# A change to a kernel

A Trainium2 kernel in raw Bass. Each change is traced through the code before it is run; then its result is given, and at the end why.

## The inputs

From the reference program:

~~~python
D_MODEL = 2048
BATCH = 1
SEQ = 512
DEPTH = 1
HEAD_DIM = D_MODEL // 16
A_HEADS = 6
A_KV_HEADS = 2
A_GROUP = A_HEADS // A_KV_HEADS
A_WINDOW = 128
B_HEADS = 6
B_PATTERNS = ((128, 1), (512, 4), (2048, 16))
M_HEADS = 4
MEM_LEN = 256
BLOCK = 128
REL_BUCKETS = 32
REL_MAX_EXACT = 16
REL_MAX_DISTANCE = 2048
D_FF = 5632
CONV_WIDTH = 3
EPS = 1e-6
NEG = -1e30
A_Q = A_HEADS * HEAD_DIM
A_KV = A_KV_HEADS * HEAD_DIM
B_W = B_HEADS * HEAD_DIM
M_W = M_HEADS * HEAD_DIM
MIX_WIDTH = A_Q + B_W + M_W
IN_COLS = A_Q + 2 * A_KV + 3 * B_W + M_W
REL_HEADS = A_HEADS + B_HEADS
kernel_name = "hybrid_swa_sink_dilated_mem_convffn"
_drawn_inputs = setup_inputs
def setup_inputs(seed: int = 0) -> dict:
    key = jax.random.key(seed)
    ks = jax.random.split(key, 20)
    f32 = jnp.float32
    def nrm(k, shape, scale):
        return jax.random.normal(k, shape, f32) * scale
    def gain(k, shape):
        return 1.0 + 0.05 * jax.random.normal(k, shape, f32)
    return {
        "x": nrm(ks[0], (BATCH, SEQ, D_MODEL), 1.0),
        "mem": nrm(ks[1], (BATCH, MEM_LEN, D_MODEL), 1.0),
        "rel_bias": nrm(ks[2], (REL_BUCKETS, REL_HEADS), 0.2),
        "g_mix_pre": gain(ks[3], (DEPTH, D_MODEL)),
        "w_in": nrm(ks[4], (DEPTH, D_MODEL, IN_COLS), D_MODEL ** -0.5),
        "a_sinks": nrm(ks[5], (DEPTH, A_HEADS), 0.5),
        "g_mem": gain(ks[6], (DEPTH, D_MODEL)),
        "w_mem_kv": nrm(ks[7], (DEPTH, D_MODEL, 2 * M_W), D_MODEL ** -0.5),
        "g_out": gain(ks[8], (DEPTH, MIX_WIDTH)),
        "w_out": nrm(ks[9], (DEPTH, MIX_WIDTH, D_MODEL), MIX_WIDTH ** -0.5),
        "g_mix_post": gain(ks[10], (DEPTH, D_MODEL)),
        "g_ffn_pre": gain(ks[11], (DEPTH, D_MODEL)),
        "w_up": nrm(ks[12], (DEPTH, D_MODEL, 2 * D_FF), D_MODEL ** -0.5),
        "conv_w": nrm(ks[13], (DEPTH, CONV_WIDTH, 2 * D_FF), CONV_WIDTH ** -0.5),
        "conv_b": nrm(ks[14], (DEPTH, 2 * D_FF), 0.01),
        "w_down": nrm(ks[15], (DEPTH, D_FF, D_MODEL), D_FF ** -0.5),
        "g_ffn_post": gain(ks[16], (DEPTH, D_MODEL)),
    }
def setup_inputs(seed=0):
    import zlib
    import numpy as np
    out = dict(_drawn_inputs(seed))
    spreads = {}
    factors = {'a_sinks': 8.0, 'conv_b': 6.922}
    for name, (base, spread) in spreads.items():
        noise = np.random.default_rng([zlib.crc32(name.encode()), seed]).standard_normal(out[name].shape)
        drawn = base * np.exp(spread * noise) if base else spread * noise
        out[name] = __import__('jax').numpy.asarray(drawn.astype(out[name].dtype))
    for name, factor in factors.items():
        out[name] = (out[name] * factor).astype(out[name].dtype)
    return out
~~~

## The kernel

This version passes the check below. Parts that the changes do not touch are left out, as marked.

~~~python
import math
from contextlib import ExitStack
import numpy as np
import concourse.bass as bass
from concourse import mybir
F32 = mybir.dt.float32
F32R = mybir.dt.float32r
BF16 = mybir.dt.bfloat16
ACT = mybir.ActivationFunctionType
ALU = mybir.AluOpType
AX = mybir.AxisListType
P = 128
D = 2048
S = 512
MEM = 256
HD = 128
TT = S // P
KT = D // P
MT = MEM // P
A_HEADS, A_KV, B_HEADS, M_HEADS = 6, 2, 6, 4
# ... lines 21 to 31 left out
FF = 5632
# ... lines 33 to 39 left out
BLK = 512
UNIT = 2048
QTR = UNIT // 4
RLEN = 640
U_MEM = 0
U_V = U_MEM + 8
U_STRIPS = U_MEM + 4
U_KA = U_V + 8
# ... lines 48 to 54 left out
HALF_S = S // 2
# ... lines 56 to 65 left out
HALF_ORDER = ([(d, half) for d in range(LAST) for half in range(2)]
              + [(d, half) for half in range(2) for d in range(LAST, N_STEP)])
# ... lines 68 to 165 left out
STEP_AT, LONE = step_of_slot()
SLOT_NORM_M = 4 * U_OUT + N_STEPS - LONE - 1
ACC_MEM, ACC_V, ACC_PAIR = 0, 4, 12
N_ACC1 = ACC_PAIR + 24
TURN_H = ((0, 1, 2, 3, 4, 5, 6, 7), (0, 1, 4, 5, 2, 3, 6, 7))
TURN_MEM, TURN_MK, TURN_X, TURN_O = 0, 16, 18, 34
def turned_in(u, r):
    if u == U_OUT - 1 and r > 0:
        return r - 1
    return {U_OUT: 4 + r, U_OUT + 1: 8 + r}.get(u)
def turn_hi_count(n):
    return n + 1 if n < TURN_MK else n + 1 - (TURN_X - TURN_MK)
NB_MEM, NB_X, NB_A, NB_B, NB_M, NB_Y = 0, 1, 2, 3, 4, 5
NB_F = NB_Y + 2 * TT
N_BATCH = NB_F + TT
SQ_MEM, SQ_X, SQ_A, SQ_B, SQ_M = 2, 5, 9, 13, 17
# ... lines 182 to 188 stand in the diff
                                 ("M", SLOT_NORM_M, 0)):
        for i in range(TT + 1):
            out.setdefault(first + i * stride, []).append((group, i if i < TT else None))
    return out
NORM_AT = norm_slots()
NORM = {"A": (NB_A, SQ_X, 0, A_HEADS, N_A), "B": (NB_B, SQ_A, A_HEADS, B_HEADS, N_A + N_B),
        "M": (NB_M, SQ_B, A_HEADS + B_HEADS, M_HEADS, N_TASKS)}
SQUARES = ([("y", c, t) for c in range(2) for t in range(TT)]
           + [("y", 2, 0), ("y", 2, 1), ("y", 3, 0), ("y", 3, 1), ("x", 0, 0), ("x", 0, 1), ("x", 1, 0),
              ("x", 1, 1), ("y", 2, 2), ("y", 2, 3), ("y", 3, 2), ("y", 3, 3), ("x", 2, 0), ("x", 2, 1),
              ("x", 3, 0), ("x", 3, 1)])
YX_NORMS = (("y", 0), ("y", 1), ("x", 0), ("x", 1), ("y", 2), ("y", 3), ("x", 2), ("x", 3))
def out_unit(u):
    v = u - U_SPLIT
    if v < 0:
        return (u - U_OUT) // 4, (u - U_OUT) % 4, range(TT)
    return 2 + v % 8 // 4, v % 4, range(v // 8 * 2, v // 8 * 2 + 2)
def y_index(c, t):
    return 4 * c + t if c < 2 else 8 + 4 * (t // 2) + 2 * (c - 2) + t % 2
def y_ring(c, t):
    return t if c < 2 else 2 * (c - 2) + t % 2
def yx_square(what, a, b):
    return SQ_M + SQUARES.index((what, a, b))
def yx_batch(what, t):
    return NB_Y + YX_NORMS.index((what, t))
def ssq_col(n):
    if n >= SQ_M:
# ... lines 216 to 223 stand in the diff
        nonlocal count
        count += 1
        out.append(("acc", count))
    for c in range(2):
        before_last()
        out.append(("unit", U_MEM + 4 * c + 4))
    for first, chunks in ((U_V, 2), (U_KA, 0), (U_OUT, 2)):
        for c in range(chunks):
            for _ in range(3):
                before_last()
            out.append(("unit", first + 4 * c + 4))
        for u in range(U_KA, U_OUT, 2) if first == U_KA else ():
            before_last()
            out.append(("unit", u + 2))
    for i in range(4):
        before_last()
# ... lines 240 to 242 left out
def acc_evacuated(u, r):
# ... lines 244 to 247 left out
    if u < U_V:
        if (u - U_MEM) % 4 == 3 and r % 2 == 1:
            return ACC_MEM + 2 * ((u - U_MEM) // 4) + r // 2
    elif u < U_KA:
        if (u - U_V) % 4 == 3:
            return ACC_V + 4 * ((u - U_V) // 4) + r
    elif u < U_OUT:
# ... lines 255 to 257 left out
def bias_tables():
    dist = (S - 1) - np.arange(RLEN)
    onehot = np.zeros((REL_BUCKETS + 2, RLEN), np.float32)
    for y, d in enumerate(dist):
# ... lines 262 to 269 left out
        c = sum(1 for w, s in B_PATTERNS if d >= 0 and d % s == 0 and d // s <= w // s)
# ... lines 271 to 275 left out
def build(nc, x, mem, rel_bias, g_mix_pre, w_in, a_sinks, g_mem, w_mem_kv, g_out, w_out,
# ... lines 277 to 281 left out
    w_mem_d = w_mem_kv.rearrange("l d n -> (l d) n")
# ... lines 283 to 288 left out
    with ExitStack() as ctx:
# ... lines 290 to 294 left out
        def sem(name):
            return ctx.enter_context(nc.semaphore(name))
        ident = sb("ident", [P, P])
        gains = sb("gains", [P, 4, KT])
# ... lines 299 to 301 left out
        junk = sb("junk", [P, D], BF16)
# ... lines 303 to 312 left out
        raw = sb("raw", [P, 2, UNIT])
# ... lines 314 to 324 left out
        (d_tok, f1) = overlay(("d_tok", [P, 4096], F32R), ("f1", [P, TT, 2, BLK], F32))
        tokens = sb("tokens", [P, TT * D])
        (mem_tok, hot, rel, stage, gain_stage, rsum) = overlay(
            ("mem_tok", [P, MT, D], F32), ("hot", [REL_BUCKETS + 2, RLEN], F32),
# ... lines 329 to 331 left out
        (x1_back_at,) = overlay(("x1_back_at", [P, TT, D], F32))
# ... lines 333 to 335 left out
        (g_f, late) = overlay(("g_f", [P, D], F32), ("late", [P, 6144], F32R))
        act_lo = sb("act_lo", [P, KT, S], F32R)
        (m_hi, m_lo) = overlay(("m_hi", [P, KT, MEM], F32R), ("m_lo", [P, KT, MEM], F32R))
# ... lines 339 to 342 left out
        resid = sb("resid", [P, TT, D])
        *quarters, snaps = overlay(*[(f"q{i}", [P, QK, 2 * P], F32) for i in range(4)],
                                   ("snaps", [P, 3, 2, HALF_S], F32))
        (_, g_row) = overlay(gap("skip_q", 24), ("g_row", [P, D], F32))
        (f0, _, d_snap) = overlay(("f0", [P, TT, 2, BLK], F32), gap("skip_raw", 16), ("d_snap", [P, 1536], F32R))
# ... lines 348 to 356 left out
        qk = tokens[:, TT * 1024:].rearrange("p (c s) -> p c s", s=S)
        scrap = probs[:, :, :].rearrange("p a b -> p (a b)").bitcast(BF16)[:, 0:D]
        mk_tok = probs_t
        both = (a11_both, a12_both, s2_both, s1_both, s3_both, s4_both, a22_both)
        lefts = tuple((x[:, 0, :, :], x[:, 1, :, :]) for x in both)
        kept_p = [snaps[:, f, :, :].rearrange("p h n -> p (h n)") for f in range(2)]
        kept_u2 = (snaps[:, 2, :, :].rearrange("p h n -> p (h n)"), junk32[:, :])
        raw_q = [raw[:, i, :].rearrange("p (k n) -> p k n", n=2 * P) for i in range(2)]
        hp_raw = raw[:, :, :].rearrange("p s (h n) -> p (s h) n", h=2)
        ring = [ctx.enter_context(nc.psum_tensor(f"ring{i}", [P, BLK], F32)) for i in range(4)]
        side = [ctx.enter_context(nc.psum_tensor(f"side{i}", [P, BLK], F32)) for i in range(4)]
        score_ps, turn_ps, value_ps = side[0:2], side[2], side[3]
        reversed_bias = nc.dram_tensor("reversed_bias", [A_HEADS + B_HEADS, RLEN], F32)
        copies = nc.dram_tensor("copies", [A_HEADS + B_HEADS, P, RLEN], F32)
        x1_d = nc.dram_tensor("x1_d", [TT, P, D], F32)
        sa_d = nc.dram_tensor("sa_d", [N_PAIRS, P, SA_OPS, HALF_S], F32)
# ... lines 373 to 379 stand in the diff
        strip_a_in, strip_b_in = sem("strip_a_in"), sem("strip_b_in")
        x_again, g_in, out_done = sem("x_again"), sem("g_in"), sem("out_done")
        b_in = {n: [sem(f"b{n}_in{i}") for i in range(2)] for n in ("11", "21", "12", "22")}
        early_in = [sem(f"early_in{i}") for i in range(3)]
        x1_out = [sem(f"x1_out{t}") for t in range(TT)]
        a_out = [sem(f"a_out{f}") for f in range(2)]
        s_out = [sem(f"s_out{i}") for i in range(3)]
        stage_in = [sem(f"stage_in{i}") for i in range(9)]
        down_in = [sem(f"down_in{i}") for i in range(4)]
        t3_out = [sem(f"t3_out{i}") for i in range(4)]
        mean_ready, diag_ready, row_added, row_kept = (sem("mean_ready"), sem("diag_ready"), sem("row_added"),
                                                       sem("row_kept"))
        x1_back, g_f_in = sem("x1_back"), sem("g_f_in")
        hi_done, lo_done, unit_used = sem("hi_done"), sem("lo_done"), sem("unit_used")
        acc_ready, acc_copied, acc_free = sem("acc_ready"), sem("acc_copied"), sem("acc_free")
        ident_ready = sem("ident_ready")
# ... lines 396 to 404 left out
        turned, turn_hi, turn_free = sem("turned"), sem("turn_hi"), sem("turn_free")
# ... lines 406 to 459 left out
        def h_t(half, k0, n):
            return x_tok[:, 2 * half:2 * half + 2, k0 * P:(k0 + n) * P].rearrange("p t (k n) -> p k t n", n=P)
# ... lines 462 to 500 left out
        def seg(d, i, n=1):
            return raw_slots[d % 4][:, i * BLK:(i + n) * BLK]
        def blocks_in(d):
            return down_in[d % 4], sum(32 if k < 2 * N_PAIRS else 48 for k in range(d % 4, d + 1, 4))
# ... lines 505 to 510 left out
        def half_width(e):
            return BLK if HALF_ORDER[e][1] and e >= 4 * N_PAIRS else 2 * BLK
        def half_source(e):
            d, half = HALF_ORDER[e]
            return seg(d, 2 * half, half_width(e) // BLK)
        def half_at(e):
            if e >= N_RING:
                first = 2 * BLK * (e - N_RING)
                return [late[:, at:at + BLK] for at in (first, first + BLK)]
# ... lines 520 to 531 left out
        def left_op(kind, p, op, m):
            slot = p % SA_SLOTS if kind == "A" else p % SB_SLOTS
            cols = slice(op * HALF_S + m * P, op * HALF_S + (m + 1) * P)
            return [x[:, cols] for x in left_at(kind, slot)]
        def stage_at(i):
# ... lines 537 to 540 left out
            elif where < 8:
# ... lines 542 to 545 left out
        def stage_sem(i):
            where = ITEMS[i][5]
            return stage_in[where], 16 * sum(1 for item in ITEMS[:i + 1] if item[5] == where)
        bank_x, bank_y, bank_v, bank_w = side[0:2], ring[2:4], ring[0:2], side[2:4]
        def f_at(n, m, what):
            row, col = int(what[0]) - 1, int(what[1]) - 1
            return (f0, f1)[n][:, m + 2 * row, col, :]
# ... lines 553 to 561 left out
        def _(sp):
            def rows(w, first, count, cols):
                return w[first:first + count * P, cols].rearrange("(k p) n -> p k n", p=P)
            def strips(u):
                h = u - U_STRIPS
                if h == 0:
                    sp.wait_ge(bias_copied, 2)
                    sp.dma_start(reversed_bias[:, :], rsum[:, :]).then_inc(bias_out, 16)
                if h == 1:
                    sp.wait_ge(bias_out, 16)
                if 1 <= h < A_HEADS + B_HEADS:
                    for head in (0, 1) if h == 1 else (h,):
                        sp.dma_start(copies[head], bass.AP(tensor=reversed_bias, offset=head * RLEN,
                                                           ap=[[0, P], [1, RLEN]])).then_inc(copied, 16)
                h = u - U_STRIPS - (A_HEADS + B_HEADS)
                if 0 <= h < A_HEADS + B_HEADS:
                    if h == 0:
                        sp.wait_ge(copied, 16 * (A_HEADS + B_HEADS))
                    dst, near = (strip_a[:, h, :], 2 * P) if h < A_HEADS else (strip_b[:, h - A_HEADS, :], S)
                    src = bass.AP(tensor=copies, offset=h * P * RLEN + S - near + P - 1,
                                  ap=[[RLEN - 1, P], [1, near]])
                    sp.dma_start(dst, src).then_inc(strip_a_in if h < A_HEADS else strip_b_in, 16)
            def load(u, src, n, part=slice(None)):
                if u >= 2:
                    sp.wait_ge(lo_done, 4 * (u - 1))
                sp.dma_start(raw[:, u % 2, :].rearrange("p (k n) -> p k n", n=n)[:, :, part],
# ... lines 588 to 593 stand in the diff
            def load_x(t):
                sp.dma_start(x_tok[:, t, :], x_d[:, t, :]).then_inc(x_in[t], 16)
            def small_loads():
                for i, g in ((1, g_mix_pre), (2, g_out), (3, g_ffn_pre)):
                    sp.dma_start(gain_stage[:, i, :], gain_row(g)).then_inc(gain_in, 16)
                sp.dma_start(hot[:, :], onehot[:, :]).then_inc(bias_in, 16)
                sp.dma_start(rel[0:REL_BUCKETS, :], rel_bias[:, :]).then_inc(bias_in, 16)
                sp.dma_start(rel[REL_BUCKETS:, :], users[:, :]).then_inc(bias_in, 16)
                for i in range(3):
                    sp.dma_start(stage[0:2 * FT, i, :], conv_w_d[i]).then_inc(conv_in, 16)
# ... lines 604 to 614 stand in the diff
                    load_x(u - 2)
            for u in range(U_V, U_KA):
                c, kk = (u - U_V) // 4, (u - U_V) % 4
                half = A_KV * HD
                if c == 0:
                    load(u, rows(w_in_d, kk * 4 * P, 4, slice(COL_VA, COL_VA + half)), BLK, slice(0, half))
                    load(u, rows(w_in_d, kk * 4 * P, 4, slice(COL_VB, COL_VB + half)), BLK, slice(half, BLK))
                else:
                    load(u, rows(w_in_d, kk * 4 * P, 4, slice(COL_VB + half, COL_VB + half + BLK)), BLK)
            def pair(u, col):
                for kh in range(2):
                    load(u + kh, rows(w_in_d, kh * 8 * P, 8, slice(col, col + 2 * P)), 2 * P)
            pair(U_KA, COL_KA)
            for i in range(3):
                pair(U_QA + 2 * i, COL_QA + 2 * i * P)
            for i in range(3):
                pair(U_B + 4 * i, COL_KB + 2 * i * P)
# ... lines 632 to 641 left out
            for u in range(U_OUT, U_FFN):
                c, kk, _ = out_unit(u)
# ... lines 644 to 651 left out
                load(u, rows(w_out_d, kk * 4 * P, 4, slice(c * BLK, (c + 1) * BLK)), BLK)
            def load_early(i, name, at):
                col, row = (FF if name[1] == "2" else 0), int(name[0]) - 1
                sp.dma_start(early[at][:, :, :], b_quarters[row][:, :, (1 - i // 2) * 2 * P + col:
# ... lines 656 to 662 left out
            sp.wait_ge(lo_done, 4 * (U_FFN - 1))
            load_b("22", 0, b22_at)
            sp.wait_ge(lo_done, 4 * U_FFN)
# ... lines 666 to 686 left out
            def load_down(d):
                v, p = pass_pair(d)
                k1, k2 = slice(2 * p * P, (2 * p + 1) * P), slice((2 * p + 1) * P, (2 * p + 2) * P)
                n1, n2 = [slice(h * D // 2 + v % 2 * BLK, h * D // 2 + v % 2 * BLK + BLK) for h in range(2)]
# ... lines 691 to 707 left out
            def load_item(i):
# ... lines 709 to 712 left out
                elif where < 4:
                    sp.wait_ge(*t_ready(CHUNKS - 1, "T4"))
                    sp.wait_ge(hp_lo_done, place(CHUNKS - 1, P5, 1) + 1)
                elif where < 8:
# ... lines 717 to 768 left out
            for w in range(first_load, H_DOWN + N_DOWN - 8):
# ... lines 770 to 789 left out
                if w == b1 + 2 * 8 + 1:
                    sp.wait_ge(hp_used, w + 1)
                    sp.dma_start(g_f[:, :], g_ffn_post.to_broadcast([P, D])).then_inc(g_f_in, 16)
# ... lines 793 to 801 left out
        def _(pool):
# ... lines 803 to 806 left out
            for c in range(PAIRED[0], CHUNKS):
# ... lines 808 to 811 left out
                pool.wait_ge(*b_landed("22", c))
                pool.wait_ge(t1_in, 16 * (c - PAIRED[0] + 1))
                pool.dma_start(b12_at[:, :, :].rearrange("p k n -> p (k n)"),
                               raw[:, 0, :], accum_op=ALU.add).then_inc(t3_in, 16)
                pool.wait_ge(hp_lo_done, place(c, P6, 1) + 1)
                pool.wait_ge(*b_landed("21", c))
                pool.dma_start(raw[:, 1, :], b21_at(c)[:, :, :].rearrange("p k n -> p (k n)"),
                               accum_op=ALU.add).then_inc(t4_in, 16)
        @block.scalar
        def _(act):
            def square(src, width, n):
                if n > 0:
                    act.wait_ge(squared, n)
                act.activation(junk[:, 0:width], src, ACT.Square,
                               accum_out=ssq[:, ssq_col(n):ssq_col(n) + 1]).then_inc(squared, 1)
            def take_root(b, n=TT):
                act.wait_ge(ms_ready, b + 1)
# ... lines 829 to 836 stand in the diff
                               ACT.Copy).then_inc(hi_done, 1)
            def turn_to_hi(n, dst, gain):
                act.wait_ge(turned, n + 1)
                act.activation(dst, turn_bank(n)[:, 0:dst.shape[-1]], ACT.Copy,
                               scale=gain).then_inc(turn_hi, 1)
            def copy_acc(n):
                wait_complete(act, n)
                src, scale = ring[n % 4], 1.0
                if n < ACC_V:
                    c, t = n // 2, n % 2
                    dst, scale = (mk_tok, mv)[c][:, t, :], rstd[:, NB_MEM, t:t + 1]
                    act.wait_ge(rstd_ready, NB_MEM + 1)
                elif n < ACC_PAIR:
                    c, t = (n - ACC_V) // 4, n % 4
                    if n == ACC_V:
                        act.wait_ge(turned, TURN_X + KT)
                    dst = v_tok[:, t, c * BLK:(c + 1) * BLK]
# ... lines 854 to 892 left out
            def y_square(c, t):
                wait_complete(act, N_ACC1 + y_index(c, t))
                square(ring[y_ring(c, t)][:, :], BLK, yx_square("y", c, t))
            def x1_square(t, half):
                act.wait_ge(x1_ready, 2 * t + half + 1)
                square(resid[:, t, half * D // 2:(half + 1) * D // 2], D // 2, yx_square("x", t, half))
            def scale_h(t, cols):
                b = yx_batch("x", t)
                act.wait_ge(rstd_ready, b + 1)
                act.activation(x_tok[:, t, cols], resid[:, t, cols], ACT.Copy,
                               scale=rstd[:, b, 0:1]).then_inc(h_scaled_act, 1)
            def h_from_psum(half, pair):
                m = 8 * half + TURN_H[half].index(pair)
                act.wait_ge(h_turned, m + 1)
                for k in (2 * pair, 2 * pair + 1):
                    act.activation(x_tok[:, 2 * half:2 * half + 2, k * P:(k + 1) * P],
                                   side[m % 4][:, k % 2 * HALF_S:(k % 2 + 1) * HALF_S]
                                   .rearrange("p (t n) -> p t n", t=2),
                                   ACT.Copy, scale=gains[:, 3, k:k + 1]).then_inc(h_ready, 1)
# ... lines 912 to 931 left out
                    take_root(yx_batch("x", 0), 1)
                if v == 10 and r in (1, 2):
                    x1_square(1, r - 1)
                if (v, r) == (11, 0):
                    take_root(yx_batch("x", 1), 1)
                if v == 12 and r < 2:
                    y_square(2, 2 + r)
                if (v, r) == (12, 3):
                    for pair in range(4):
                        h_from_psum(0, pair)
                if (v, r) == (13, 3):
                    h_to_hi(OP_A11, 0)
                    h_to_hi(OP_A11, 1)
                if (v, r) == (14, 3):
                    h_to_hi(OP_A12, 0)
                    h_to_hi(OP_A12, 1)
# ... lines 948 to 957 stand in the diff
                    if u < U_MEM + 3 and r < 2:
                        for k in range(4 * (u + 1) + 2 * r, 4 * (u + 1) + 2 * r + 2):
                            turn_to_hi(TURN_MEM + k, m_hi[:, k, :], gains[:, 0, k:k + 1])
                    if (u, r) in SQUARE_AT:
                        what, t = SQUARE_AT[u, r]
                        if what == "mem":
                            for landed in mem_in:
                                act.wait_ge(landed, 16)
                            square(mem_tok[:, t, :], D, t)
                        else:
                            act.wait_ge(x_in[t], 16)
                            square(x_tok[:, t, :], D, SQ_MEM + t)
                    if (u, r) == (U_MEM + 3, 0):
                        take_root(NB_MEM, MT)
                    if (u, r) == (U_MEM + 5, 0):
                        take_root(NB_X)
# ... lines 974 to 984 left out
                    if 0 <= k < KT:
                        turn_to_hi(TURN_X + k, act_hi[:, k, :], gains[:, 1, k:k + 1])
# ... lines 987 to 991 left out
                    if k is not None:
                        turn_to_hi(TURN_O + k, act_hi[:, k, :], gains[:, 2, k:k + 1])
# ... lines 994 to 997 left out
                if u == U_OUT - 1:
                    copy_acc(N_ACC1 - 1)
                    for k in (3,):
                        turn_to_hi(TURN_O + k, act_hi[:, k, :], gains[:, 2, k:k + 1])
                if u == U_OUT + 2:
                    for k in range(12, KT):
                        turn_to_hi(TURN_O + k, act_hi[:, k, :], gains[:, 2, k:k + 1])
                    act.dma_start(g_row[:, :], g_mix_post.to_broadcast([P, D])).then_inc(g_in, 16)
                    act.dma_start(resid[:, :, :], x_d).then_inc(x_again, 16)
            def hp_to_hi(h):
# ... lines 1008 to 1014 left out
                elif p == FROM_B11:
                    act.wait_ge(*b_landed("11", c))
                elif p == FROM_B21:
                    act.wait_ge(*b_landed("21", c))
                elif p == FROM_B22:
# ... lines 1020 to 1024 left out
            def half_to_hi(e):
                d, half = HALF_ORDER[e]
# ... lines 1027 to 1030 left out
                act.wait_ge(block_sum, block_sum_count(d, "T3" if d < 2 * N_PAIRS else "T2" if half == 0 else "T4"))
# ... lines 1032 to 1044 left out
            def f_square(n, t):
# ... lines 1046 to 1050 left out
                act.activation(junk[:, 0:2 * BLK].rearrange("p (h c) -> p h c", h=2), f_row(n, t), ACT.Square,
# ... lines 1052 to 1066 left out
            scale_h(3, slice(D // 2, D))
# ... lines 1068 to 1095 left out
            def snap_paired(c, i, f):
# ... lines 1097 to 1103 left out
                elif i == 1:
                    if not first:
                        act.wait_ge(c21_folded, folds(c - 1, f))
                    elif f:
# ... lines 1108 to 1111 left out
                elif i == 2:
# ... lines 1113 to 1119 left out
            def snap(c, i, f):
                if i < 3:
# ... lines 1122 to 1124 left out
                    elif c > 0:
# ... lines 1126 to 1135 left out
            def sum_to_hi(op, batch=None):
# ... lines 1137 to 1139 left out
                elif op == OP_S1:
                    act.wait_ge(sum_ready, 3)
                    src = s1_val
                elif op == OP_S3:
# ... lines 1144 to 1146 left out
                elif op == OP_S4:
# ... lines 1148 to 1152 left out
                k = slice(0, QK) if batch is None else slice(4 * batch, 4 * batch + 4)
# ... lines 1154 to 1219 left out
            def row_root(t):
                act.wait_ge(mean_ready, t + 1)
                act.wait_ge(f_squared, TT + t + 1)
                act.activation(root[:, NB_F + t, 0:1], ssq_f[:, t, 1:2], ACT.Sqrt, bias=mean0[:, t:t + 1],
                               scale=1.0 / D).then_inc(root_ready, 1)
# ... lines 1225 to 1245 left out
        def _(dve):
# ... lines 1247 to 1252 left out
            def split_lo(u, r):
                s = u % 2
                dve.wait_ge(hi_done, 4 * u + r + 1)
                q = slice(r * QTR, (r + 1) * QTR)
                dve.tensor_tensor(w_lo[:, s, q], raw[:, s, q], w_hi[:, s, q].bitcast(F32),
                                  ALU.subtract).then_inc(lo_done, 1)
            def total(dst, a, b):
                dve.tensor_tensor(dst, a, b, ALU.add).then_inc(t_done, 1)
            def make_t(c, name):
# ... lines 1262 to 1269 left out
                elif name == "T2":
# ... lines 1271 to 1274 left out
                elif name == "T3":
# ... lines 1276 to 1286 left out
            def turn_to_lo(n, dst, hi, gain):
                dve.wait_ge(turn_hi, turn_hi_count(n))
                dve.scalar_tensor_tensor(out=dst, in0=turn_bank(n)[:, 0:dst.shape[-1]], scalar=gain,
                                         in1=hi.bitcast(F32), op0=ALU.mult,
                                         op1=ALU.subtract).then_inc(turn_free, 1)
# ... lines 1292 to 1335 left out
            def y_gain(c, t):
                dve.wait_ge(squared, yx_square("y", c, t) + 1)
                cols = slice(c * BLK, (c + 1) * BLK)
                dve.tensor_tensor(x_tok[:, t, cols], ring[y_ring(c, t)][:, :], g_row[:, cols],
                                  ALU.mult).then_inc(acc_free, 1)
            def y_mean(t):
# ... lines 1342 to 1346 left out
                dve.tensor_scalar(mean_sq[:, b, 0:1], ssq_y[:, t:t + 1], 1.0 / D, EPS, ALU.mult,
# ... lines 1348 to 1352 left out
            def x1(t, half):
                cols = slice(half * D // 2, (half + 1) * D // 2)
                if half == 1:
                    dve.wait_ge(acc_free, y_index(3, t) + 1)
                dve.scalar_tensor_tensor(out=resid[:, t, cols], in0=x_tok[:, t, cols],
                                         scalar=rstd[:, yx_batch("y", t), 0:1], in1=resid[:, t, cols],
                                         op0=ALU.mult, op1=ALU.add).then_inc(x1_ready, 1)
            def x1_stats(t):
                c = ssq_col(yx_square("x", t, 0))
                dve.wait_ge(squared, yx_square("x", t, 0) + 1)
                dve.tensor_scalar(mean0[:, t:t + 1], ssq[:, c:c + 1], 1.0 / D, EPS, ALU.mult,
# ... lines 1364 to 1366 left out
                dve.scalar_tensor_tensor(out=mean_sq[:, yx_batch("x", t), 0:1], in0=ssq[:, c + 1:c + 2],
                                         scalar=1.0 / D, in1=mean0[:, t:t + 1], op0=ALU.mult,
                                         op1=ALU.add).then_inc(ms_ready, 1)
            def scale_h(t, cols=slice(0, D)):
                dve.wait_ge(x1_ready, 2 * t + 2)
                dve.tensor_scalar(x_tok[:, t, cols], resid[:, t, cols], rstd[:, yx_batch("x", t), 0:1], None,
                                  ALU.mult).then_inc(h_scaled, 1)
            def h_from_psum(pair):
                dve.wait_ge(h_turned, pair + 1)
                for k in (2 * pair, 2 * pair + 1):
                    dve.tensor_scalar(x_tok[:, 0:2, k * P:(k + 1) * P],
                                      side[pair % 4][:, k % 2 * HALF_S:(k % 2 + 1) * HALF_S]
                                      .rearrange("p (t n) -> p t n", t=2), gains[:, 3, k:k + 1], None,
# ... lines 1380 to 1388 left out
            def split_step(v, r):
# ... lines 1390 to 1401 left out
                    x1(1, r)
                    if r == 0:
                        x1_stats(0)
                    else:
                        one_rstd(yx_batch("x", 0))
                if (v, r) == (11, 0):
                    x1_stats(1)
                    one_rstd(yx_batch("x", 1))
                    scale_h(0)
                    scale_h(1)
                if v == 12 and r < 2:
                    y_gain(2, 2 + r)
                if (v, r) == (13, 3):
                    for pair in range(4, 8):
                        h_from_psum(pair)
                if (v, r) == (14, 0):
# ... lines 1418 to 1427 stand in the diff
                    if u < U_MEM + 3 and r < 2:
                        for k in range(4 * (u + 1) + 2 * r, 4 * (u + 1) + 2 * r + 2):
                            turn_to_lo(TURN_MEM + k, m_lo[:, k, :], m_hi[:, k, :], gains[:, 0, k:k + 1])
                    if (u, r) == (U_MEM + 1, 2):
                        dve.wait_ge(bias_ready, 1)
                        for i in range(2):
                            dve.tensor_copy(rsum[:, i * RLEN // 2:(i + 1) * RLEN // 2],
                                            ring[2 + i][0:A_HEADS + B_HEADS, 0:RLEN // 2]).then_inc(bias_copied, 1)
                    if (u, r) == (U_MEM + 2, 2):
                        dve.wait_ge(conv_turned, 1)
                        dve.tensor_copy(conv[:, :, :], ring[2][:, 0:8 * FT].rearrange("p (i c) -> p i c", i=4)
                                        ).then_inc(conv_ready, 1)
                        dve.tensor_copy(gains[:, 1:4, :], ring[2][:, 8 * FT:8 * FT + 3 * KT]
                                        .rearrange("p (i c) -> p i c", i=3)).then_inc(conv_ready, 1)
                    if (u, r) == (U_MEM + 3, 0):
                        dve.wait_ge(squared, SQ_MEM)
                        rstd_batch(NB_MEM, ssq[:, 0:SQ_MEM], MT, D)
                    if (u, r) == (U_MEM + 4, 3):
                        dve.wait_ge(x_in[TT - 1], 16)
# ... lines 1447 to 1449 left out
                    if (u, r) == (U_MEM + 5, 0):
                        dve.wait_ge(squared, SQ_X)
                        dve.wait_ge(x_squared, 1)
                        rstd_batch(NB_X, ssq[:, SQ_MEM:SQ_MEM + TT], TT, D)
# ... lines 1454 to 1457 left out
                    if u == U_MEM + 5 and r == 0:
                        for i in range(2):
                            dve.wait_ge(turned, TURN_MK + i + 1)
                            dve.tensor_copy(mk_t[:, 2 * i:2 * i + 2, :],
                                            side[(TURN_MK + i) % 4][:, :].rearrange("p (h s) -> p h s", h=2)
                                            ).then_inc(turn_free, 1)
                    k = 4 * u + r - SLOT_TURN_X
                    if 0 <= k < KT:
                        turn_to_lo(TURN_X + k, act_lo[:, k, :], act_hi[:, k, :], gains[:, 1, k:k + 1])
# ... lines 1467 to 1479 left out
                    if k is not None:
                        turn_to_lo(TURN_O + k, act_lo[:, k, :], act_hi[:, k, :], gains[:, 2, k:k + 1])
# ... lines 1482 to 1488 left out
                if u in (U_OUT - 1, U_OUT + 2):
                    for k in (3,) if u < U_OUT else range(12, KT):
                        turn_to_lo(TURN_O + k, act_lo[:, k, :], act_hi[:, k, :], gains[:, 2, k:k + 1])
# ... lines 1492 to 1508 left out
            def both_times(x):
                return x.rearrange("p (b n) -> p b n", b=1).to_broadcast([P, 2, BLK])
# ... lines 1511 to 1548 left out
            def sum_to_lo(op, batch=None):
                src = {OP_S2: s2_val, OP_S1: s1_val, OP_S3: a11, OP_S4: a12, OP_A22: a22}[op]
                k = slice(0, QK) if batch is None else slice(4 * batch, 4 * batch + 4)
# ... lines 1552 to 1583 left out
            scale_h(3, slice(0, D // 2))
# ... lines 1585 to 1641 left out
            def left_sums(c):
                def combine(dst, a, b, op):
                    dve.tensor_tensor(dst, a, b, op).then_inc(left_sum, 1)
                lo, hi = slice(0, HALF_S), slice(HALF_S, S)
# ... lines 1646 to 1680 left out
            def after(w):
# ... lines 1682 to 1691 left out
                elif e >= -1 and e % 2 and e < 2 * LAST:
# ... lines 1693 to 1735 left out
                if c < CHUNKS:
# ... lines 1737 to 1742 left out
                    if s == (5 if c in PAIRED else 10) and c > 0:
                        for half in range(2):
                            (c11_paired if c in PAIRED else c11)(c, half)
# ... lines 1746 to 1772 left out
                if w % 2 == 0 and 0 <= k < TT:
# ... lines 1774 to 1776 left out
                    dve.tensor_scalar(mean0[:, k:k + 1], ssq_f[:, k, 0:1], 1.0 / D, EPS, ALU.mult,
# ... lines 1778 to 1805 left out
        def _(pe):
# ... lines 1807 to 1810 left out
            def tokens_quarter(u, r, k0, n, first, last, before=None, ks=range(4)):
                s = u % 2
                for k in ks:
                    if before is not None:
                        before(k0 + k)
                    mm = three(ring[n % 4][:, :], act_hi[:, k0 + k, r * P:(r + 1) * P],
                               act_lo[:, k0 + k, r * P:(r + 1) * P],
                               w_hi[:, s, k * BLK:(k + 1) * BLK], w_lo[:, s, k * BLK:(k + 1) * BLK],
                               first and k == 0, last and k == 3)
                return mm
            def pair_quarter(s, kh, r, bank, before=None):
                j = r // 2
                for k in range(4 * (r % 2), 4 * (r % 2) + 4):
                    if before is not None:
                        before(k)
                    c = slice(k * 2 * P + j * P, k * 2 * P + (j + 1) * P)
# ... lines 1827 to 1829 left out
            def turn(n, srcs):
                if n >= TURN_O + 4 and n < TURN_O + 12:
                    pe.wait_ge(turn_free, n)
                elif n >= 4:
                    pe.wait_ge(turn_free, n - 3)
# ... lines 1835 to 1837 left out
            def scores(n):
# ... lines 1839 to 1842 left out
                elif n >= 2:
# ... lines 1844 to 1861 left out
            def values(n):
# ... lines 1863 to 1867 left out
                for i in range(nk):
                    if kind == "A":
                        v = v_tok[:, k0 + i, (h // 3) * HD:(h // 3 + 1) * HD]
                    elif kind == "B":
# ... lines 1872 to 1885 left out
            def q_copied(n):
# ... lines 1887 to 1889 left out
                elif kind == "B":
# ... lines 1891 to 1919 left out
                return y_index(c, t - 2) + 1 if c >= 2 else y_index(c - 1, t) + 1
            def turn_mem(k):
                turn(TURN_MEM + k, [mem_tok[:, t, k * P:(k + 1) * P] for t in range(MT)])
            def turned_o(k):
                pe.wait_ge(turn_free, TURN_O + k + 1)
            def turn_o(k):
                turn(TURN_O + k, [resid[:, t, k * P:(k + 1) * P] for t in range(TT)])
            def turn_h(half, pairs):
                for pair in pairs:
                    m = 8 * half + TURN_H[half].index(pair)
                    if m in (8, 9, 10, 11):
                        pe.wait_ge(h_ready_dve, 2 * m - 14)
                    elif m >= 4:
                        pe.wait_ge(h_ready, 2 * m - 6 if m < 8 else 2 * m - 14)
                    for k in (2 * pair, 2 * pair + 1):
                        for t in range(2):
# ... lines 1936 to 1948 stand in the diff
                        pe.wait_ge(o_scaled, 3 * TT)
                        for k in range(12, KT):
                            turn_o(k)
                if u == U_MEM + 5:
                    pe.wait_ge(conv_ready, 2)
                    pe.wait_ge(acc_copied, 2)
# ... lines 1955 to 1969 stand in the diff
                    if (u, r) == (U_MEM + 2, 2):
                        conv_columns()
                    k = 4 * u + r - SLOT_TURN_X
                    if 0 <= k < KT:
                        if k == 0:
                            pe.wait_ge(x_scaled, TT // 2)
                            pe.wait_ge(x_scaled_act, TT // 2)
                        turn(TURN_X + k, [x_tok[:, t, k * P:(k + 1) * P] for t in range(TT)])
                    if 4 * u + r in STEP_AT:
                        step(STEP_AT[4 * u + r])
                    k = turned_in(u, r)
                    if k is not None:
                        if k == 0:
                            pe.wait_ge(o_scaled, TT)
                        if k == 2:
                            pe.wait_ge(acc_copied, N_ACC1 - 1)
# ... lines 1986 to 1989 left out
                    if u < U_V:
                        c, kk, t = u // 4, u % 4, r // 2
                        n = ACC_MEM + 2 * c + t
                        for k in (2 * (r % 2), 2 * (r % 2) + 1):
                            K = 4 * kk + k
                            mm = three(ring[n % 4][:, :], m_hi[:, K, t * P:(t + 1) * P],
                                       m_lo[:, K, t * P:(t + 1) * P],
                                       w_hi[:, u % 2, k * BLK:(k + 1) * BLK],
                                       w_lo[:, u % 2, k * BLK:(k + 1) * BLK], K == 0, K == KT - 1)
                        done = kk == 3 and r % 2 == 1
                    elif u < U_KA:
                        if u < U_V + 4 and r == 0:
                            pe.wait_ge(turn_free, TURN_X + 4 * (u - U_V + 1))
                        c, kk = (u - U_V) // 4, (u - U_V) % 4
                        n = ACC_V + 4 * c + r
                        if kk == 0:
                            pe.wait_ge(acc_copied, n - 3)
                        mm = tokens_quarter(u, r, 4 * kk, n, kk == 0, kk == 3)
                        done = kk == 3
                    elif u < U_OUT:
# ... lines 2010 to 2015 left out
                    else:
                        c, kk, ts = out_unit(u)
# ... lines 2018 to 2021 left out
                        if kk == 0 and c > 0 and ks[0] == 0:
# ... lines 2023 to 2028 left out
                        mm = tokens_quarter(u, t, 4 * kk, y_ring(c, t), kk == 0, kk == 3,
                                            turned_o if c == 0 and r == 0 else None, ks)
                        done = kk == 3 and ks[-1] == 3
                    if r == 3:
                        mm.then_inc(unit_used, 1)
                    elif done:
# ... lines 2035 to 2046 left out
            def product(c, p, f):
# ... lines 2048 to 2050 left out
                if p == P1:
                    if c == 0:
                        pe.wait_ge(acc_free, y_index(2, 2 + f) + 1)
                    elif c == 1:
                        pe.wait_ge(h_ready, QK + 2 * (4 + f) + 2)
                    elif c - 1 in PAIRED:
# ... lines 2057 to 2059 left out
                elif p == P2:
# ... lines 2061 to 2064 left out
                elif p in SNAP_OF:
                    pe.wait_ge(snap_done, snap_count(c, SNAP_OF.index(p) - 1, f))
                elif p == P7:
# ... lines 2068 to 2076 left out
                for k in range(QK):
                    if c == 0 and f == 0 and p <= P6 and k % 4 == 0:
                        pe.wait_ge(left_lo, LEFT_COUNT[LEFT_OF[p]] - 1 + k // 4)
                    w = slice(k * P, (k + 1) * P)
# ... lines 2081 to 2093 left out
            def operands(d, half):
                pe.wait_ge(hp_lo_done, H_DOWN + HALF_ORDER.index((d, half)) + 1)
                if half == 0:
# ... lines 2097 to 2116 left out
            def down_product(d, name, m):
# ... lines 2118 to 2121 left out
                half, at = {"p3": (0, 0), "p7": (0, 1), "p1": (1, 0), "p5": (1, 1),
# ... lines 2123 to 2125 left out
                w_hi_, w_lo_ = [x[:, at * BLK:(at + 1) * BLK] for x in half_at(HALF_ORDER.index((d, half)))]
                return three(bank_of(v, name, m)[:, :], hi, lo, w_hi_, w_lo_, j == 0, j == N_PAIRS - 1)
            for d in range(N_STEP - 4):
                for half, names in enumerate((("p3", "p7"), ("p1", "p5")) if d < 2 * N_PAIRS else (("p6", "p2"), ("p4",))):
                    operands(d, half)
# ... lines 2131 to 2134 left out
            for half, names in ((0, ("p6", "p2")), (1, ("p4",))):
                for m in range(2):
                    for d in range(N_STEP - 4, N_STEP):
                        if m == 0:
                            operands(d, half)
# ... lines 2140 to 2143 left out
            for t in range(2):
                pe.wait_ge(diag_ready, t + 1)
                for h in range(2):
# ... lines 2147 to 2152 left out
                    pe.matmul(row_bank(t)[h][:, :], ident[:, :], x1_back_at[:, t, h * D // 2:h * D // 2 + BLK],
                              start=False, stop=True).then_inc(row_added, 1)
def kernel(**inputs):
# ... lines 2156 to 2166 left out
    args.append(nc.dram_tensor("out", (1, S, D), F32, kind="ExternalOutput").ap())
# ... lines 2168 to 2170 left out
~~~

## The check

Each version is built for the chip and then run in the instruction-level simulator with its race detector on. The run must end, and the outputs must be finite and agree with the reference within bounds. A version can fail by a data race, a semaphore race, a deadlock, NaN or inf, wrong values, a read of memory that it has not written, or a refusal by the build. The simulator fills memory that was never written with NaN and refuses most reads of bytes that still belong to an earlier tile.

## Change 1, to the kernel above

~~~diff
--- before.py
+++ after.py
@@ -182,7 +182,7 @@
 SQUARE_AT = {(0, 3): ("mem", 0), (1, 2): ("mem", 1), (2, 2): ("x", 0), (2, 3): ("x", 1), (3, 3): ("x", 2)}
 X_SCALE_AT = {(5, 1): (0, 1), (6, 0): (2, 3)}
 SLOT_TURN_X = 4 * U_V - 5
-MEM_PIECES = (slice(0, BLK), slice(BLK, 2 * BLK), slice(2 * BLK, D))
+MEM_PIECES = (slice(0, 2 * P), slice(2 * P, BLK), slice(BLK, 2 * BLK), slice(2 * BLK, D))
 def norm_slots():
     out = {}
     for group, first, stride in (("A", 4 * (U_B + 8) + 1, 2), ("B", 4 * (U_M + 2) + 2, 1),
@@ -216,8 +216,12 @@
         what, a, b = SQUARES[n - SQ_M]
         n = SQ_M + (4 * a + b if what == "y" else 4 * TT + 2 * a + b)
     return n if n < SQ_X else n + 1
+def in_halves(u):
+    return u < U_V
 def raw_count(u):
-    return 16 * (u // 2 + 1 + sum(1 for w in range(U_V, U_V + 4) if w <= u and w % 2 == u % 2))
+    return 16 * sum((2 if U_V <= w < U_V + 4 else 1) for w in range(u % 2, u + 1, 2) if w > 0)
+def half_count(u):
+    return 16 * sum(in_halves(w) for w in range(u % 2, u + 1, 2) if w > 0)
 def completions():
     out, count = [], 0
     def before_last():
@@ -373,7 +377,9 @@
         t3_d = nc.dram_tensor("t3_d", [2, N_PAIRS, P, BLK], F32)
         sb_d = nc.dram_tensor("sb_d", [N_PAIRS, P, SB_OPS, HALF_S], F32)
         raw_in = [sem(f"raw_in{i}") for i in range(2)]
-        mem_in, x_in = [sem(f"mem_in{i}") for i in range(3)], [sem(f"x_in{t}") for t in range(TT)]
+        half_in = [sem(f"half_in{i}") for i in range(2)]
+        first_in = [sem(f"first_in{i}") for i in range(4)]
+        mem_in, x_in = [sem(f"mem_in{i}") for i in range(4)], [sem(f"x_in{t}") for t in range(TT)]
         gain_mem_in = sem("gain_mem_in")
         gain_in, bias_in, conv_in, sinks_in = sem("gain_in"), sem("bias_in"), sem("conv_in"), sem("sinks_in")
         bias_out, copied = sem("bias_out"), sem("copied")
@@ -588,6 +594,15 @@
                              src).then_inc(raw_in[u % 2], 16)
                 if part.start != 0:
                     strips(u)
+            def load_parts(u, w, row, cols):
+                n = 1 if u == 0 else 2
+                for k in range(0, 4, n):
+                    if u >= 2:
+                        sp.wait_ge(lo_done, 4 * (u - 2) + k + n)
+                    landed = first_in[k] if u == 0 else (half_in if k else raw_in)[u % 2]
+                    sp.dma_start(raw[:, u % 2, k * BLK:(k + n) * BLK].rearrange("p (k n) -> p k n", n=BLK),
+                                 rows(w, row + k * P, n, cols)).then_inc(landed, 16)
+                strips(u)
             sp.dma_start(gain_stage[:, 0, :], gain_row(g_mem)).then_inc(gain_mem_in, 16)
             def load_mem(i):
                 sp.dma_start(mem_tok[:, :, MEM_PIECES[i]], mem_d[:, :, MEM_PIECES[i]]).then_inc(mem_in[i], 16)
@@ -604,11 +619,12 @@
                 sp.dma_start(stage[0:2 * FT, 3, :], conv_b_d).then_inc(conv_in, 16)
                 sp.dma_start(sinks[:, :], a_sinks.to_broadcast([P, A_HEADS])).then_inc(sinks_in, 16)
             load_mem(0)
+            load_mem(1)
             for u in range(U_V):
                 c, kk = u // 4, u % 4
-                load(u, rows(w_mem_d, kk * 4 * P, 4, slice(c * BLK, (c + 1) * BLK)), BLK)
+                load_parts(u, w_mem_d, kk * 4 * P, slice(c * BLK, (c + 1) * BLK))
                 if u < 2:
-                    load_mem(u + 1)
+                    load_mem(u + 2)
                 if u == 1:
                     small_loads()
                 if 2 <= u < 2 + TT:
@@ -829,8 +845,13 @@
                 act.activation(root[:, b, 0:n], mean_sq[:, b, 0:n], ACT.Sqrt).then_inc(root_ready, 1)
             def split_hi(u, r):
                 s = u % 2
+                if u == 0:
+                    act.wait_ge(first_in[r], 16)
+                elif r == 0:
+                    act.wait_ge(raw_in[s], raw_count(u))
+                elif r == 2 and in_halves(u):
+                    act.wait_ge(half_in[s], half_count(u))
                 if r == 0:
-                    act.wait_ge(raw_in[s], raw_count(u))
                     if u >= 2:
                         act.wait_ge(unit_used, u - 1)
                 act.activation(w_hi[:, s, r * QTR:(r + 1) * QTR], raw[:, s, r * QTR:(r + 1) * QTR],
@@ -948,10 +969,11 @@
             act.wait_ge(gains_turned, 1)
             act.activation(gains[:, 0, :], side[3][:, 0:KT], ACT.Copy).then_inc(gains_ready, 1)
             act.wait_ge(gains_ready, 1)
-            for k in range(4):
-                turn_to_hi(TURN_MEM + k, m_hi[:, k, :], gains[:, 0, k:k + 1])
-            for r in range(4):
-                split_hi(0, r)
+            for half in range(2):
+                for k in (2 * half, 2 * half + 1):
+                    turn_to_hi(TURN_MEM + k, m_hi[:, k, :], gains[:, 0, k:k + 1])
+                for r in (2 * half, 2 * half + 1):
+                    split_hi(0, r)
             for u in range(U_FFN - 1):
                 for r in range(4):
                     split_hi(u + 1, r)
@@ -1418,10 +1440,11 @@
                     h_to_lo(OP_A11, 0)
                     h_to_lo(OP_A11, 1)
             dve.wait_ge(gains_ready, 1)
-            for k in range(4):
-                turn_to_lo(TURN_MEM + k, m_lo[:, k, :], m_hi[:, k, :], gains[:, 0, k:k + 1])
-            for r in range(4):
-                split_lo(0, r)
+            for half in range(2):
+                for k in (2 * half, 2 * half + 1):
+                    turn_to_lo(TURN_MEM + k, m_lo[:, k, :], m_hi[:, k, :], gains[:, 0, k:k + 1])
+                for r in (2 * half, 2 * half + 1):
+                    split_lo(0, r)
             for u in range(U_FFN - 1):
                 for r in range(4):
                     split_lo(u + 1, r)
@@ -1936,13 +1959,14 @@
                             mm = pe.transpose(side[m % 4][:, (2 * (k % 2) + t) * P:(2 * (k % 2) + t + 1) * P],
                                               x_tok[:, 2 * half + t, k * P:(k + 1) * P], ident[:, :])
                     mm.then_inc(h_turned, 1)
-            pe.wait_ge(mem_in[0], 16)
             for k in range(4):
+                if k % 2 == 0:
+                    pe.wait_ge(mem_in[k // 2], 16)
                 if k == 3:
                     pe.wait_ge(gains_ready, 1)
                 turn_mem(k)
             for u in range(U_FFN):
-                if u < U_MEM + 4:
+                if 0 < u < U_MEM + 4:
                     pe.wait_ge(turn_free, TURN_MEM + 4 * (u + 1))
                 if U_OUT <= u < U_OUT + 4:
                     if u == U_OUT + 3:
@@ -1955,15 +1979,18 @@
                     for i in range(2):
                         turn(TURN_MK + i, [mk_tok[:, t, h * HD:(h + 1) * HD]
                                            for h in (2 * i, 2 * i + 1) for t in range(MT)])
-                if u > 0:
+                if u > 0 and not in_halves(u):
                     pe.wait_ge(lo_done, 4 * (u + 1))
                 for r in range(4):
+                    if (u == 0 or in_halves(u)) and r < 2:
+                        pe.wait_ge(lo_done, 4 * u + 2 * (r + 1))
                     if u == 0 and r < 2:
-                        pe.wait_ge(lo_done, 2 * (r + 1))
-                    if u < U_MEM + 3 and r < 2:
-                        if u < 2 and r == 0:
-                            pe.wait_ge(mem_in[u + 1], 16)
-                        for k in range(4 * (u + 1) + 2 * r, 4 * (u + 1) + 2 * r + 2):
+                        pe.wait_ge(turn_free, TURN_MEM + 2 * (r + 1))
+                    i = r - 2 if u == 0 else r
+                    if u < U_MEM + 3 and i in (0, 1):
+                        if u < 2 and i == 0:
+                            pe.wait_ge(mem_in[u + 2], 16)
+                        for k in range(4 * (u + 1) + 2 * i, 4 * (u + 1) + 2 * i + 2):
                             turn_mem(k)
                     if (u, r) == (U_MEM + 1, 2):
                         bias_by_distance()
~~~

### Trace

1. Hunks in order.
 - `MEM_PIECES` goes from three column slices to four: 0:256, 256:512, 512:1024, 1024:2048.
 - `in_halves`, a new `raw_count` and `half_count` set the DMA wait values.
 - New semaphores: `half_in` (2), `first_in` (4), and `mem_in` grows from 3 to 4.
 - `load_parts` fills `raw[:, u % 2, :]` in quarters for u = 0 and in halves for u = 1..7. The sync queue calls it in place of `load`, and issues two mem pieces ahead of it.
 - `split_hi` waits on `first_in`, `raw_in` or `half_in`.
 - ACT and DVE prologues interleave two turns with two splits, twice.
 - PE waits on `mem_in[0..1]`, then on `lo_done` and `turn_free` in halves. In unit 0 the turns of k = 4..7 move from r = 0,1 to r = 2,3.

2. Mem pieces. `turn_mem(k)` reads columns k*128 to (k+1)*128 of `mem_tok`. Turns 0,1 read 0:256 (piece 0); turns 2,3 read 256:512 (piece 1). The PE line `pe.wait_ge(mem_in[k // 2], 16)` at k = 0 and k = 2 names exactly these. Unit 0, i = 0 waits `mem_in[2]` and turns 4..7, columns 512:1024. Unit 1 waits `mem_in[3]` and turns 8..11; unit 2 turns 12..15 of the same piece. Issue on sync: pieces 0 and 1, unit 0, piece 2, unit 1, piece 3, with no wait among them. The square's `for landed in mem_in` covers all four. Every piece has its writer before its reader.

3. `load_parts` geometry. For u = 0, n = 1: k = 0..3 writes columns k*512 to (k+1)*512, from rows `row + k*P`, one block. For u ≥ 1, n = 2: columns 0:1024, then 1024:2048. The old call placed block k at k*512 as well. `QTR` is 512, so quarter r is block r, and quarters 0,1 form the first half. Source [128, n, 512] and destination [128, n, 512] agree.

4. Do the new counts meet the increments?
 - `raw_in[1]`: unit 1 adds 16 and `raw_count(1)` = 16; unit 3 gives 32.
 - `raw_in[0]`: unit 0 adds nothing; units 2, 4, 6 give 16, 32, 48, and `raw_count(6)` = 48.
 - Unit 8 adds two loads: 80, and `raw_count(8)` = 16*(1+1+1+2) = 80. Unit 9 on the odd side: 1, 3, 5, 7 give 64, plus 32 is 96, and the function gives 96. Unit 12 is beyond the doubled range: 2, 4, 6 one each, 8, 10 two each, 12 one, so 8*16 = 128 on both sides.
 - `half_in[1]`: units 1, 3, 5, 7 give 16 to 64, and `half_count(7)` = 64. `half_in[0]`: units 2, 4, 6 give 16 to 48.
 - `first_in[r]` is filled once, to 16.

5. Can a later DMA's increments satisfy an earlier wait? The Trainium skill's DMA page warns that two DMAs in flight on one semaphore make partial counts meaningless. Unit 3's first half waits `lo_done` ≥ 4*(1)+0+2 = 6, which is `split_lo(1, 1)`; that waited on `hi_done` ≥ 6, whose ACT instruction followed the wait on `raw_in[1]` ≥ 16. Unit 3's second half waits `lo_done` ≥ 8, after `split_lo(1, 3)`, hence after the wait on `half_in[1]` ≥ 16. Unit 8 uses `load` with `lo_done` ≥ 28, all of unit 6. No two generations are in flight on one semaphore, apart from the pair within a unit of 8..11, where the full sum is awaited.

6. Overwriting `raw` while it is read. The readers of columns 0:1024 of unit u-2 are `split_hi` and `split_lo` at r = 0,1. `lo_done` ≥ 4(u-2)+2 covers both, because `split_lo` waits for the matching `hi_done`. For k = 2 the bound is 4(u-2)+4, equal to the old 4(u-1). So `load_x` and `strips`, issued after the second half, follow the same `lo_done` value as before.

7. Start-up for circular waiting.
 - PE: turns 0,1,2, then `gains_ready` and turn 3. Nothing here needs a weight.
 - ACT: turn 0,1, split 0,1 of unit 0, turn 2,3, split 2,3. `first_in` comes from sync with no wait. DVE has the same order.
 - `turn_hi_count(n)` = n+1 for n < 16, and ACT's turn order is still 0,1,2,3, so `turn_hi` counts stand. `hi_done` counts 1..4 also stand.
 - PE unit 0: r = 0 needs `lo_done` 2 and `turn_free` 2; r = 1 needs 4 and 4. The DVE prologue gives all of them.
 - PE r = 2 turns 4,5 and r = 3 turns 6,7; `turn(7)` waits `turn_free` ≥ 4. ACT reaches turn 4 in loop u = 0, r = 0 after `split_hi(1, 0)`, which needs only `raw_in[1]`. PE needs nothing from that point to issue turn 4, so it closes.

8. First products. Unit 0 r = 0 has t = 0 and K = 0,1: it reads `m_hi`, `m_lo` of k 0,1 and quarters 0,1. `turn_free` ≥ 2 covers the former, `lo_done` ≥ 2 the latter. r = 1 uses K = 2,3, covered by 4 and 4. r = 2,3 repeat K = 0..3 with t = 1. Does the dropped entry wait for u = 0 leave a gap? It was `turn_free` ≥ 4, now required at r = 1 before K = 2 is read.

9. Middle and last in-halves units. Unit 1: `turn_free` ≥ 8 comes from DVE loop u = 0, r = 0,1; `lo_done` ≥ 6 then 8. ACT's `split_hi(2, 0)` waits `unit_used` ≥ 1, from unit 0's r = 3 product, which awaits turns 6,7 and `turn_free` 4. Then ACT's turns 8,9 follow PE unit 1, r = 0, reachable with `lo_done` 6 from loop u = 0. Unit 7: `lo_done` ≥ 30, then 32, both produced in DVE loop u = 6. Unit 8 is outside `in_halves` and keeps 36.

10. Does the weaker entry wait expose another bank? Unit 4 first writes `ring[2]` (n = 2). DVE reads `ring[2]` and `ring[3]` for the bias at (1, 2) and `ring[2]` for the conv columns at (2, 2). PE now enters unit 4 with `lo_done` ≥ 18, which is `split_lo(4, 1)` in DVE loop u = 3, behind both copies. The Trainium skill's PSUM page calls the VectorE queue strict FIFO, and its VectorE page has the next op start only once the pipe empties, so the copies have finished. `conv_columns()` on PE at (2, 2) comes after r = 1's wait for 12, the value formerly awaited at entry.

11. Turn banks. The body picking the bank in `turn` is left out, but each turn n ≥ 4 here waits `turn_free` ≥ n-3, so turn n-4 is already read by ACT and DVE. The move to r = 2,3 keeps the order 0..15. `side[3]` is guarded at k = 3 by `gains_ready`.

12. Correction to step 1's sense of wait coverage: `split_hi` tests `u == 0` first, so `raw_count(0)` = 0 is never used; no empty wait exists. Seven added semaphores cannot be totalled against the 256 on the core, of which some are reserved, since many `sem` lines are left out. Left-out users of `raw_in` cannot be checked either.

13. Weighing. No fault was found on the printed lines. The riskiest new access is the half refill of `raw` while the other half is still being split; `sp.wait_ge(lo_done, 4 * (u - 2) + k + n)` closes it, with `half_in` kept apart from `raw_in`. The forecast is a pass.

Verdict before the run: it passes the check (chance of passing: 89 in 100).

### Result

The version passed the check. It also gave the right result on a Trainium2 chip.

## Why change 1 passed

A near version failed with a semaphore race:

~~~text
SemaphoreRace: Activation (I-1552) waits for semaphore $100 raw_in0 >= 16, which can be met by SP (I-55) (incremented it to 16) and also by SP (I-58) (incremented it to 64): on hardware the wait may pass after either.
~~~

From that version to this one:

~~~diff
--- before.py
+++ after.py
@@ -219,10 +219,8 @@
 def in_halves(u):
     return u < U_V
-def pieces(u):
-    if u == 0:
-        return 4
-    return 2 if in_halves(u) or U_V <= u < U_V + 4 else 1
 def raw_count(u):
-    return 16 * sum(pieces(w) for w in range(u % 2, u + 1, 2))
+    return 16 * sum((2 if U_V <= w < U_V + 4 else 1) for w in range(u % 2, u + 1, 2) if w > 0)
+def half_count(u):
+    return 16 * sum(in_halves(w) for w in range(u % 2, u + 1, 2) if w > 0)
 def completions():
     out, count = [], 0
@@ -380,4 +378,6 @@
         sb_d = nc.dram_tensor("sb_d", [N_PAIRS, P, SB_OPS, HALF_S], F32)
         raw_in = [sem(f"raw_in{i}") for i in range(2)]
+        half_in = [sem(f"half_in{i}") for i in range(2)]
+        first_in = [sem(f"first_in{i}") for i in range(4)]
         mem_in, x_in = [sem(f"mem_in{i}") for i in range(4)], [sem(f"x_in{t}") for t in range(TT)]
         gain_mem_in = sem("gain_mem_in")
@@ -596,10 +596,11 @@
                     strips(u)
             def load_parts(u, w, row, cols):
-                n = 4 // pieces(u)
+                n = 1 if u == 0 else 2
                 for k in range(0, 4, n):
                     if u >= 2:
                         sp.wait_ge(lo_done, 4 * (u - 2) + k + n)
+                    landed = first_in[k] if u == 0 else (half_in if k else raw_in)[u % 2]
                     sp.dma_start(raw[:, u % 2, k * BLK:(k + n) * BLK].rearrange("p (k n) -> p k n", n=BLK),
-                                 rows(w, row + k * P, n, cols)).then_inc(raw_in[u % 2], 16)
+                                 rows(w, row + k * P, n, cols)).then_inc(landed, 16)
                 strips(u)
             sp.dma_start(gain_stage[:, 0, :], gain_row(g_mem)).then_inc(gain_mem_in, 16)
@@ -846,10 +847,9 @@
                 s = u % 2
                 if u == 0:
-                    act.wait_ge(raw_in[s], 16 * (r + 1))
-                elif in_halves(u):
-                    if r % 2 == 0:
-                        act.wait_ge(raw_in[s], raw_count(u) - 16 * (r == 0))
+                    act.wait_ge(first_in[r], 16)
                 elif r == 0:
                     act.wait_ge(raw_in[s], raw_count(u))
+                elif r == 2 and in_halves(u):
+                    act.wait_ge(half_in[s], half_count(u))
                 if r == 0:
                     if u >= 2:
~~~

The likeliest break was consuming unit 0 in four pieces. SP issues all four quarter DMAs with no wait among them, so they may land in any order. The line that keeps it right is `landed = first_in[k] if u == 0 else (half_in if k else raw_in)[u % 2]`: each in-flight piece has its own semaphore, and `act.wait_ge(first_in[r], 16)` can be met only by quarter r.

The near version sent all four to `raw_in[u % 2]` and waited `16 * (r + 1)`. Its message names that: Activation's wait for raw_in0 >= 16 could be met by I-55 or by I-58, likely the first and fourth quarters. The halves had the same flaw: unit 1's first wait was `raw_count(u) - 16`, met by either half; the message does not reach it.

The rule is the message's, and the Trainium skill's DMA page agrees: unordered DMAs in flight on one semaphore can fill each other's count, so each in-flight slot needs its own unless the wait counts them all. The near version's chip run is not run.

Across units, `sp.wait_ge(lo_done, 4 * (u - 2) + k + n)` holds a half's refill until the old half was split, so `raw_in` and `half_in` never carry two generations of halves at once. Units 8 to 11 do put two loads on `raw_in`, but wait for the full sum.

The trace in hindsight. The forecast was right. Steps 4 and 5 decided it: counts per semaphore, then no wait that different DMAs can meet. Step 7 cleared the start-up of a cycle.

Step 10 is loose. It says "the next op start only once the pipe empties"; the VectorE page adds that a next op that is not held starts earlier. The conclusion needs only that `split_lo(4, 1)` stands well behind both copies in a strict FIFO queue, and it does.

Recounted and correct: `raw_count(8)` 80, `raw_count(9)` 96, unit 12 128, seven added semaphores. Step 11 rested on a left-out bank body and step 12 left the semaphore total and other `raw_in` users open; the pass settles that the build accepted them.

To carry over. When a load is cut into DMAs that are consumed piece by piece, check that each piece in flight has its own semaphore, or that its wait asks for the sum of all in flight, or that each increment the wait does not count is ordered after the wait or after the increments it counts; a running count of unordered pieces on one semaphore does not say which piece landed.
